# A change to a kernel

A Trainium2 kernel in raw Bass for eight cores. Each change is traced through the code before it is run; then its result is given, and at the end why.

## The inputs

From the reference program:

~~~python
D_MODEL = 1024
BATCH = 8
SEQ = 2048
DEPTH = 2
DEC_BATCH = 128
DEC_SEQ = 1
PAST_LEN = 16384
PAGE_SIZE = 128
D_A = D_MODEL
N_GROUPS_A = 4
CHUNK = 128
D_B = D_MODEL
CONV_W = 3
D_C = D_MODEL
POOL_WINDOWS = (2, 4, 8, 16)
N_GROUPS_C = len(POOL_WINDOWS)
G_C = D_C // N_GROUPS_C
POOL_BUF = max(POOL_WINDOWS) - 1
D_FF = 4 * D_MODEL
N_BRANCH = 3
ALPHA = float((2 * DEPTH) ** 0.25)
BETA = float((8 * DEPTH) ** -0.25)
LN_EPS = 1e-5
IN_SPLITS = (D_A, 2 * D_A, 2 * D_A + D_B, 2 * D_A + 2 * D_B, 2 * D_A + 3 * D_B, 2 * D_A + 3 * D_B + D_C)
D_IN = 2 * D_A + 3 * D_B + D_C + N_BRANCH * D_MODEL
kernel_name = "hybrid_gmlp_conv_pool_decoder_step"
def setup_inputs(seed: int = 0) -> dict:
    key = jax.random.key(seed)
    ks = jax.random.split(key, 24)
    f32 = jnp.float32
    nrm = lambda k, shape, s: (jax.random.normal(k, shape, f32) * s).astype(f32)
    return {
        'x_prompt': nrm(ks[0], (BATCH, SEQ, D_MODEL), 1.0),
        'x_sample': nrm(ks[1], (DEC_BATCH, DEC_SEQ, D_MODEL), 1.0),
        'state_conv': nrm(ks[2], (DEPTH, DEC_BATCH, CONV_W - 1, D_B), 1.0),
        'state_pool': nrm(ks[3], (DEPTH, DEC_BATCH, POOL_BUF, D_C), 1.0),
        'w_in': nrm(ks[4], (DEPTH, D_MODEL, D_IN), D_MODEL ** -0.5),
        'lnv_g': 1.0 + nrm(ks[5], (DEPTH, D_A), 0.02),
        'lnv_b': nrm(ks[6], (DEPTH, D_A), 0.02),
        'w_spatial': nrm(ks[7], (DEPTH, N_GROUPS_A, CHUNK, CHUNK), CHUNK ** -0.5),
        'b_spatial': 1.0 + nrm(ks[8], (DEPTH, N_GROUPS_A, CHUNK), 0.02),
        'w_proj_a': nrm(ks[9], (DEPTH, D_A, D_MODEL), BETA * D_A ** -0.5),
        'conv_w': nrm(ks[10], (DEPTH, CONV_W, D_B), CONV_W ** -0.5),
        'conv_b': nrm(ks[11], (DEPTH, D_B), 0.02),
        'w_proj_b': nrm(ks[12], (DEPTH, D_B, D_MODEL), BETA * D_B ** -0.5),
        'w_pool': nrm(ks[13], (DEPTH, N_GROUPS_C, G_C, G_C), G_C ** -0.5),
        'pool_scale': 0.5 + nrm(ks[14], (DEPTH, D_C), 0.1),
        'w_proj_c': nrm(ks[15], (DEPTH, D_C, D_MODEL), BETA * D_C ** -0.5),
        'w_o': nrm(ks[16], (DEPTH, D_MODEL, D_MODEL), BETA * D_MODEL ** -0.5),
        'ln1_g': 1.0 + nrm(ks[17], (DEPTH, D_MODEL), 0.02),
        'ln1_b': nrm(ks[18], (DEPTH, D_MODEL), 0.02),
        'w_ff1': nrm(ks[19], (DEPTH, D_MODEL, D_FF), D_MODEL ** -0.5),
        'w_ff2': nrm(ks[20], (DEPTH, D_FF, D_MODEL), BETA * D_FF ** -0.5),
        'ln2_g': 1.0 + nrm(ks[21], (DEPTH, D_MODEL), 0.02),
        'ln2_b': nrm(ks[22], (DEPTH, D_MODEL), 0.02),
    }
~~~

## The kernel

This version passes the check below. Parts that the changes do not touch are left out, as marked.

~~~python
import numpy as np
from contextlib import ExitStack
import concourse.bass as bass
import concourse.mybir as mybir
from concourse.bass_utils import run_bass_kernel_spmd
F32 = mybir.dt.float32
BF16 = mybir.dt.bfloat16
AF = mybir.ActivationFunctionType
ALU = mybir.AluOpType
D = 1024
DEPTH = 2
NCORE = 8
SEQ = 2048
NSAMP = 16
NPASS = 2
PT = SEQ // NPASS
SP_ = NSAMP
NTOK = PT + 128
NT128 = PT // 128
WT_S = [(0, 384), (384, 384), (768, 256 + SP_)]
WT_P = [(0, 512), (512, 512)]
ALPHA = float((2 * DEPTH) ** 0.25)
LN_EPS = 1e-5
POOL_W = (2, 4, 8, 16)
HALO = 16
NSLOT = 10
NFA = 4
NFB = 2
C_U, C_V, C_BG, C_CG, C_XB, C_XC, C_GATE = 0, 1024, 2048, 3072, 4096, 5120, 6144
PV_LNVG, PV_LNVB, PV_CW0, PV_CW1, PV_CW2, PV_CB, PV_PS = range(7)
NPV = 7
STEPS = [(l, p) for l in range(DEPTH) for p in range(NPASS)]
NSTEP = len(STEPS)
def has_samples(k):
    return STEPS[k][1] == 0
def n_tiles(k):
    return 9 if has_samples(k) else 8
def blocks(k):
    return WT_S if has_samples(k) else WT_P
def block_tiles(k, w):
    return list(range(3 * w, 3 * w + 3)) if has_samples(k) else list(range(4 * w, 4 * w + 4))
def block_of(k, i):
    return i // 3 if has_samples(k) else i // 4
def next_layer(k):
    l, p = STEPS[k]
    return l + 1 if p == NPASS - 1 and l + 1 < DEPTH else None
def tile_width(i):
    return 128 if i < NT128 else SP_
def merge_items(k):
    return [(jp, jj, w) for jp in range(4) for jj in range(2) for w in range(len(blocks(k)))]
class Counts:
    def __init__(self, nc, es, known):
        self.nc = nc
        self.es = es
        self.known = known
        self.table = {}
        self.sems = {}
        self.n = {}
    def sem(self, name):
        if name not in self.sems:
            self.sems[name] = self.es.enter_context(self.nc.semaphore(name))
        return self.sems[name]
    def up(self, name, *events):
        self.n[name] = self.n.get(name, 0) + 1
        for ev in events:
            self.table[ev] = (name, self.n[name])
        return self.sem(name), 1
    def landed(self, name, *events):
        self.n[name] = self.n.get(name, 0) + 16
        for ev in events:
            self.table[ev] = (name, self.n[name])
        return self.sem(name), 16
    def at(self, *ev):
        return self.known.get(ev, ("unknown", 1))
    def final(self, name):
        return self.known.get(("final", name), ("unknown", 1))
    def put(self, key, place):
        self.table[("place", key)] = place
    def place(self, key):
        return self.known.get(("place", key), 0)
    def close(self):
        for name in self.n:
            self.table[("final", name)] = (name, self.n[name])
        return self.table
class Seq:
    def __init__(self, e, counts):
        self.e = e
        self.counts = counts
        self.seen = {}
    def wait_ge(self, name, value):
        if self.seen.get(name, 0) < value:
            self.seen[name] = value
            self.e.wait_ge(self.counts.sem(name), value)
class Rotor:
    def __init__(self, n):
        self.n = n
        self.held = []
    def take(self, key):
        self.held.append(key)
        i = len(self.held) - 1
        return i % self.n, (self.held[i - self.n] if i >= self.n else None)
class Banks:
    def __init__(self):
        self.age = [0] * 8
        self.held = [None] * 8
        self.n = 0
    def take(self, banks, key):
        self.n += 1
        before = []
        for b in banks:
            self.age[b] = self.n
            if self.held[b] is not None and self.held[b] not in before:
                before.append(self.held[b])
            self.held[b] = key
        return banks[0], before
    def one(self, key):
        return self.take([min(range(8), key=lambda b: (self.age[b], b))], key)
    def two(self, key):
        q = min(range(4), key=lambda q: (max(self.age[2 * q], self.age[2 * q + 1]), q))
        return self.take([2 * q, 2 * q + 1], key)
    def keep(self, b):
        self.age[b] = self.age[b + 1] = 1 << 30
    def release(self, b):
        self.n += 1
        self.age[b] = self.age[b + 1] = self.n
# ... lines 126 to 146 left out
STAGE = stage_order()
STAGE_N = {key: n for n, key in enumerate(STAGE)}
def stage_row(key):
    return STAGE_N[key] % 2
def stage_before(key):
    n = STAGE_N[key]
    return STAGE[n - 2] if n >= 2 else None
def small_order():
    out = {}
    for k in range(NSTEP):
        for kind in ("v", 0, 2):
            for i in range(n_tiles(k)):
                out[(k, kind, i)] = len(out) % 8
    return out
SMALL = small_order()
# ... lines 162 to 184 left out
def write_program(known):
    nc = bass.Bass("TRN2", target_bir_lowering=False)
    es = ExitStack()
    C = Counts(nc, es, known)
    at, up, landed = C.at, C.up, C.landed
    def din(name, shape):
        return nc.dram_tensor(name, list(shape), F32, kind="ExternalInput").ap()
    def dout(name, shape):
        return nc.dram_tensor(name, list(shape), F32, kind="ExternalOutput").ap()
# ... lines 194 to 223 left out
    hx = nc.dram_tensor("hx", [NPASS, 9 * 128, D], F32, kind="Internal").ap()
    w_pp = nc.dram_tensor("w_pp", [DEPTH, D, D], BF16, kind="Internal").ap()
    def sb(name, shape, dt=F32):
        return es.enter_context(nc.sbuf_tensor(name, list(shape), dt))
    R = sb("R", [128, 9, D])
    T = sb("T", [128, 8, NTOK], BF16)
# ... lines 230 to 242 left out
    ident = sb("ident", [128, 128])
    identb = sb("identb", [128, 128], BF16)
    ones = sb("ones", [128, 128])
    maskt = sb("maskt", [128, 128])
# ... lines 247 to 262 left out
    ps = es.enter_context(nc.psum_tensor("ps", [128, 8 * 512], F32))
    hv = B2[:, :].rearrange("p (c t) -> p c t", c=8)
    xb = B2[:, :].rearrange("p (i d) -> p i d", i=9)
    mg = B1[:, 0:8 * NTOK].rearrange("p (c t) -> p c t", c=8)
    av = mg
    xh = B1[:, :].rearrange("p (i d) -> p i d", i=9)
    fold_view = xctm[:, :, :].rearrange("p a d -> p (a d)").rearrange("p (m n) -> p m n", m=8)
    def bank(key, a, n):
        b = C.place(key)
        return ps[:, b * 512 + a:b * 512 + a + n]
    def pv(l, v, c):
        i = (l * NPV + v) * 8 + c
        return pvec[:, i:i + 1]
    def unit(key):
        return ring[:, C.place(key), :, :]
    def dunit(key):
        s = min(C.place(key), NSLOT - 2)
        return ring[:, s:s + 2, :, :].rearrange("p a k n -> p (a k n)").rearrange("p (k n) -> p k n", k=8)
    def pool_state(key):
        return ring[:, C.place(key), :, :].rearrange("p k n -> p (k n)").rearrange("p (h d) -> p h d", h=2)
    def x_source(k, i):
        l, p = STEPS[k]
        if l == 0:
            return x_p[p * PT + i * 128:p * PT + (i + 1) * 128, :]
        return hx[p, i * 128:(i + 1) * 128, :]
    block = es.enter_context(nc.Block())
    @block.gpsimd
    def _(engine):
        q = Seq(engine, C)
        place = [0]
        held = [None] * NSLOT
        def slot(key):
            s = place[0] % NSLOT
            place[0] += 1
            if held[s] is not None:
                q.wait_ge(*at("used", held[s]))
            held[s] = key
            C.put(key, s)
            return s
        def load_unit(key, src):
            s = slot(key)
            engine.dma_start(out=ring[:, s, :, :], in_=src.rearrange("(kc p) n -> p kc n", p=128)).then_inc(
                *landed(f"weights_in_{s}", ("in", key)))
        def load_dunit(key, src):
            place[0] += place[0] % 2
            s = place[0] % NSLOT
            slot(key)
            slot(key)
            C.put(key, s)
            view = ring[:, s:s + 2, :, :].rearrange("p a k n -> p (a k n)").rearrange("p (k n) -> p k n", k=8)
            engine.dma_start(out=view, in_=src.rearrange("(kc p) n -> p kc n", p=128)).then_inc(
                *landed(f"weights_in_{s}", ("in", key)))
        def first_x(i):
            if i < NT128:
                engine.dma_start(out=xb[:, i, :], in_=x_p[i * 128:(i + 1) * 128, :]).then_inc(
                    *landed(f"x_in_{i}", ("xb", 0, i)))
            else:
                q.wait_ge(*at("rows zeroed"))
                engine.dma_start(out=xb[0:SP_, 8, :], in_=x_s[0:SP_, :]).then_inc(*landed(f"x_in_{i}", ("xb", 0, i)))
        def merge_loads(k, br, proj):
            l = STEPS[k][0]
            for jp in range(4):
                if br == 2:
                    q.wait_ge(*at("wpp", l, jp // 2))
                load_unit(("wproj", k, br, jp), proj[l, :, jp * 256:(jp + 1) * 256])
                c0 = C_GATE + br * D + jp * 256
                load_unit(("wgate", k, br, jp), w_in[l, :, c0:c0 + 256])
        def load_dunit_in_two(key, src):
            s = place[0] % NSLOT
            slot(key)
            slot(key)
            C.put(key, s)
            view = ring[:, s:s + 2, :, :].rearrange("p a k n -> p (a k n)").rearrange("p (k n) -> p k n", k=8)
            for n in range(2):
                engine.dma_start(out=view[:, :, n * 256:(n + 1) * 256],
                                 in_=src[:, n * 256:(n + 1) * 256].rearrange("(kc p) n -> p kc n", p=128)).then_inc(
                    *landed(f"weights_in_{s + n}", ("in", key, n)))
        first_x(0)
        for k in range(NSTEP):
# ... lines 342 to 380 left out
            for g in range(4):
# ... lines 382 to 389 left out
                if g == 1 and k + 1 < NSTEP:
                    q.wait_ge(*at("branch done", k, 2))
                    for i in range(n_tiles(k + 1)):
                        if STEPS[k + 1][0] > 0:
                            q.wait_ge(*at("stored", k - 1, i))
                        engine.dma_start(out=xb[:, i, :], in_=x_source(k + 1, i)).then_inc(
                            *landed(f"x_in_{i}", ("xb", k + 1, i)))
    @block.tensor
    def _(engine):
        q = Seq(engine, C)
        banks = Banks()
        def one(key):
            b, before = banks.one(key)
            for old in before:
                q.wait_ge(*at("taken", old))
            C.put(key, b)
            return b
        def two(key):
            b, before = banks.two(key)
            for old in before:
                q.wait_ge(*at("taken", old))
            C.put(key, b)
            return b
        def accumulate(out, pairs):
            n = len(pairs)
            for m, (a, b) in enumerate(pairs):
                ins = engine.matmul(out, a, b, start=m == 0, stop=m == n - 1)
            return ins
        def columns(b, a, n):
            return ps[:, b * 512 + a:b * 512 + a + n]
        def transpose_x(i):
            b = one(("xt", i))
            pt = ps[:, b * 512:(b + 1) * 512].bitcast(BF16)
            q.wait_ge(*at("setup"))
            q.wait_ge(*at("xb", 0, i))
            for c in range(8):
                ins = engine.transpose(pt[:, c * 128:(c + 1) * 128], xb[:, i, c * 128:(c + 1) * 128], identb[:, :])
            ins.then_inc(*up("pe_transposed", ("xt", i)))
        def transpose_rows(key, src):
            b = two(key)
            for c in range(8):
                ins = engine.transpose(columns(b, c * 128, 128), src[:, c * 128:(c + 1) * 128], ident[:, :])
            ins.then_inc(*up("pe_transposed", ("transposed", key)))
        def v_half(k, i, h, b):
            key = ("v", k, i)
            q.wait_ge(*at("x in T", k, i))
            if k == 0 and i < 4:
                q.wait_ge(*at("x in T low", k, i))
            wv = dunit(("wv", k, h))
            if k == 0 and h == 0:
                for n in range(2):
                    q.wait_ge(*at("in", ("wv", k, h), n))
                    ins = accumulate(columns(b, n * 256, 256),
                                     [(T[:, kc, i * 128:(i + 1) * 128], wv[:, kc, n * 256:(n + 1) * 256])
                                      for kc in range(8)])
                ins.then_inc(*up("pe_v", (key, h), *([("used", ("wv", k, h))] if i == n_tiles(k) - 1 else [])))
                return
            q.wait_ge(*at("in", ("wv", k, h)))
            ev = [(key, h)] + ([("used", ("wv", k, h))] if i == n_tiles(k) - 1 else [])
            accumulate(columns(b + h, 0, 512),
                       [(T[:, kc, i * 128:(i + 1) * 128], wv[:, kc, :]) for kc in range(8)]).then_inc(
                *up("pe_v", *ev))
        def v_tile(k, i, b=None):
            if b is None:
                b = two(("v", k, i))
                v_half(k, i, 0, b)
            else:
                banks.release(b)
            v_half(k, i, 1, b)
        def layer_sums(l):
            b = one(("sums", l))
            q.wait_ge(*at("masked", l))
            engine.matmul(columns(b, 0, 512), ones[:, :], stage[:, stage_row(("lcw", l)), 0:512], start=True,
                          stop=True).then_inc(*up("pe_sums", ("sums", l)))
        def conv_state(l):
            q.wait_ge(*at("conv state", l))
            transpose_rows(("cst", l), stage[:, stage_row(("cst", l)), :])
        def w_stationary(key, wkey, cc, src, k, w, sem, *ev):
            t0, n = blocks(k)[w]
            b = one(key)
            q.wait_ge(*at("in", wkey))
            wu = unit(wkey)
            accumulate(columns(b, 0, n),
                       [(wu[:, kc, cc * 128:(cc + 1) * 128], src[:, kc, t0:t0 + n]) for kc in range(8)]).then_inc(
                *up(sem, key, *ev))
        def merge(k, br):
            items = merge_items(k)
            nw = len(blocks(k))
            for t in range(len(items) + 2):
                if t < len(items):
# ... lines 480 to 491 left out
        def fold(k, h, m):
            wc = dunit(("wc", k, h))
            g, kk = m // 2, m % 2
            b = one(("fold", k, h, m))
            q.wait_ge(*at("wpT", k))
            q.wait_ge(*at("in", ("wc", k, h)))
            ev = [("used", ("wc", k, h))] if m == 7 else []
            accumulate(columns(b, 0, 512),
                       [(wpT[:, g * 2 + dd, kk * 128:(kk + 1) * 128], wc[:, g * 2 + dd, :]) for dd in range(2)]
                       ).then_inc(*up("pe_fold", ("fold", k, h, m), *ev))
        def x_stationary(key, wkeys, src, i, sem, *ev):
            b = two(key)
            for h in range(2):
                q.wait_ge(*at("in", wkeys[h]))
                wh = dunit(wkeys[h])
                ins = accumulate(columns(b + h, 0, 512),
                                 [(src[:, kc, i * 128:(i + 1) * 128], wh[:, kc, :]) for kc in range(8)])
            ins.then_inc(*up(sem, key, *ev))
        def pool_tile(k, i):
            l, p = STEPS[k]
# ... lines 512 to 515 left out
            q.wait_ge(*at("pool consts"))
            cur = xccar[:, :] if i == NT128 - 1 else xctm[:, C.place(("xc", k, i)), :]
            first = i == 0 and p == 0
            if i == 0:
                prev = xccar[:, :]
            else:
                prev = xccar[:, :] if i == NT128 else xctm[:, C.place(("xc", k, i - 1)), :]
            if i == NT128:
                q.wait_ge(*at("in", ("spool", k)))
                st = pool_state(("spool", k))
            for cc in range(8):
                g = cc // 2
                o = columns(b, cc * 128, n)
                cs = slice(cc * 128, (cc + 1) * 128)
                if i < NT128:
                    ins = engine.matmul(o, cur[:, cs], bands[:, g * 3 + (1 if first else 0), :], start=True, stop=first)
                    if not first:
                        ins = engine.matmul(columns(b, cc * 128, HALO), prev[:, cs], bands[:, g * 3 + 2, 0:HALO],
                                            start=False, stop=True)
                else:
                    engine.matmul(o, st[:, 0, cs], selb[:, 0, g, :], start=True, stop=False)
                    engine.matmul(o, st[:, 1, cs], selb[:, 1, g, :], start=False, stop=False)
                    ins = engine.matmul(o, cur[:, cs], i8wb[:, g, :], start=False, stop=True)
            ins.then_inc(*up("pe_pool", key, *([("used", ("spool", k))] if i == NT128 else [])))
        def ff1(k, g, j, w):
            for i in block_tiles(k, w):
                q.wait_ge(*at("h in T", k, i))
            ev = [("used", ("wf1", k, g, j // 2))] if j % 2 == 1 and w == len(blocks(k)) - 1 else []
            w_stationary(("f1", k, g, j, w), ("wf1", k, g, j // 2), j % 2, T, k, w, "pe_f1", *ev)
        def ff2(k, g, i):
            key = ("f2", k, g, i)
            pair = k == NSTEP - 1 and g == 3
            b = two(key)
            qs = (2, 3) if pair else (g,)
            for qq in qs:
                q.wait_ge(*at("squared", k, qq, block_of(k, i)))
            for h in range(2):
                pairs = []
                for qq, src in zip(qs, (av, hv)):
                    q.wait_ge(*at("in", ("wf2", k, qq, h)))
                    wf = dunit(("wf2", k, qq, h))
                    pairs += [(src[:, kc, i * 128:(i + 1) * 128], wf[:, kc, :]) for kc in range(8)]
                ev = [("used", ("wf2", k, qq, h)) for qq in qs] if i == n_tiles(k) - 1 else []
                accumulate(columns(b + h, 0, 512), pairs).then_inc(*up("pe_f2", (key, h), *ev))
        for k in range(NSTEP):
            l, p = STEPS[k]
            nt, nw = n_tiles(k), len(blocks(k))
            if k == 0:
                early = {}
                for i in range(3):
                    transpose_x(i)
                    early[i] = two(("v", 0, i))
                    banks.keep(early[i])
                    v_half(0, i, 0, early[i])
                transpose_x(3)
                for i in range(9):
                    if 5 <= i + 2 < 9:
                        transpose_x(i + 2)
                    v_tile(0, i, early.get(i))
                    if i == 2:
                        transpose_x(4)
                    if i == 7:
                        layer_sums(0)
            else:
                for i in range(nt):
                    v_tile(k, i)
            for cp in range(4):
                if k == 0 and cp == 1:
                    conv_state(0)
                if has_samples(k) and cp == 1:
                    q.wait_ge(*at("xhs", k))
                    transpose_rows(("xhs", k), stage[:, stage_row(("xhs", k)), :])
                if has_samples(k) and cp == 2:
                    q.wait_ge(*at("vn", k))
                    transpose_rows(("cvs", k), zsf[:, :, :].rearrange("p c t -> p (c t)"))
                for cc in range(2):
                    c = cp * 2 + cc
                    g = c // 2
                    for w in range(nw):
                        ev = [("used", ("wu", k, cp))] if cc == 1 and w == nw - 1 else []
                        w_stationary(("u", k, c, w), ("wu", k, cp), cc, T, k, w, "pe_u", *ev)
                        b = one(("sp", k, c, w))
                        tl = block_tiles(k, w)
                        q.wait_ge(*at("xh", k, tl[-1]))
                        q.wait_ge(*at("layer consts", l))
                        for i in tl:
                            if i < NT128:
                                ins = engine.matmul(columns(b, (i - tl[0]) * 128, 128), xh[:, i, c * 128:(c + 1) * 128],
                                                    WsT[:, g, :], start=True, stop=True)
                            else:
                                ins = engine.matmul(columns(b, (i - tl[0]) * 128, SP_), xh[:, 8, c * 128:(c + 1) * 128],
                                                    WsS[:, g, :], start=True, stop=True)
                        ins.then_inc(*up("pe_spatial", ("sp", k, c, w)))
            merge(k, 0)
            if p == 0:
# ... lines 611 to 613 left out
            for cp in range(4):
                if next_layer(k) and cp == 2:
                    layer_sums(next_layer(k))
                for cc in range(2):
                    c = cp * 2 + cc
                    for w in range(nw):
                        for kind in ("cg", "xb", "bg"):
                            ev = [("used", ("w" + kind, k, cp))] if cc == 1 and w == nw - 1 else []
                            w_stationary((kind, k, c, w), ("w" + kind, k, cp), cc, T, k, w, "pe_conv", *ev)
# ... lines 623 to 638 left out
            for t in range(nt):
                q.wait_ge(*at("merged", k, block_of(k, t)))
                ev = [("used", ("wo", k, h)) for h in range(2)] if t == nt - 1 else []
                x_stationary(("wos", k, t), [("wo", k, h) for h in range(2)], mg, t, "pe_wo", *ev)
            for w in range(nw):
                for j in range(8):
                    ff1(k, 0, j, w)
            for g in range(4):
                if g > 0:
                    for j in range(8):
                        for w in range(nw):
                            ff1(k, g, j, w)
                if k == NSTEP - 1 and g == 2:
                    continue
                for i in range(nt):
                    ff2(k, g, i)
    @block.scalar
    def _(engine):
        q = Seq(engine, C)
        rows = Rotor(NFA)
        xrows = Rotor(4)
        def f_row(key):
            s, old = rows.take(key)
            if old is not None:
                q.wait_ge(*at("fa free", old))
            C.put(("fa", key), s)
            return s
        def x_row(key):
            s, old = xrows.take(key)
            if old is not None and old[0] == "hrow" and old[2] == 0:
                q.wait_ge(*at("x row free", old))
            C.put(key, s)
            return s
        def to_stage(key, src, n=128):
            old = stage_before(key)
            if old is not None:
                q.wait_ge(*at("stage free", old))
            return engine.activation(out=stage[0:n, stage_row(key), :], in_=src, func=AF.Copy)
        def transposed_x(i):
            b = C.place(("xt", i))
            q.wait_ge(*at("xt", i))
            pt = ps[:, b * 512:(b + 1) * 512].bitcast(BF16)
            if i < 4:
                engine.activation(out=T[:, 4:8, i * 128:(i + 1) * 128],
                                  in_=pt.rearrange("p (c t) -> p c t", c=8)[:, 4:8, :],
                                  func=AF.Copy).then_inc(*up("act_x_in_T", ("x in T", 0, i)))
                return
            engine.activation(out=T[:, :, i * 128:(i + 1) * 128], in_=pt.rearrange("p (c t) -> p c t", c=8),
                              func=AF.Copy).then_inc(*up("act_x_in_T", ("x in T", 0, i), ("taken", ("xt", i))))
        def v_root(k, i):
            s = SMALL[(k, "v", i)]
            q.wait_ge(*at("v stats", k, i))
            q.wait_ge(*at("setup"))
            engine.activation(out=sm[:, s, 0:1], in_=mv[:, s, 1:2], func=AF.Sqrt, bias=epsb[:, :],
                              scale=1.0).then_inc(*up("act_root", ("v root", k, i)))
        def v_norm(k, i):
            key = ("v", k, i)
            s = SMALL[(k, "v", i)]
            q.wait_ge(*at("v scale", k, i))
            ev = [("taken", key)] if i < 8 else []
            engine.activation(out=xh[:, i, :], in_=bank(key, 0, 1024), func=AF.Identity, bias=sm[:, s, 2:3],
                              scale=sm[:, s, 1:2]).then_inc(*up("act_xh", ("xh", k, i), *ev))
            if i == 8:
                skey = ("xhs", k)
                if stage_before(skey):
                    q.wait_ge(*at("stage free", stage_before(skey)))
                engine.activation(out=stage[:, stage_row(skey), :], in_=bank(key, 0, 1024), func=AF.Identity,
                                  bias=sm[:, s, 2:3], scale=sm[:, s, 1:2]).then_inc(
                    *up("act_xh", ("xhs", k), ("taken", key)))
        def merge(k, br):
            for t, (jp, jj, w) in enumerate(merge_items(k)):
                n = blocks(k)[w][1]
                key = ("gate", k, br, t)
                s = f_row(key)
                q.wait_ge(*at(*key))
                engine.activation(out=fa[:, s, 0:n], in_=bank(key, 0, n), func=AF.Sigmoid).then_inc(
                    *up("act_gate", ("sigmoid", k, br, t), ("taken", key)))
        def fold(k, h, m):
            key = ("fold", k, h, m)
            if h == 1:
                q.wait_ge(*at("wpp", STEPS[k][0], 0))
            q.wait_ge(*at(*key))
            engine.activation(out=fold_view[:, m, :], in_=bank(key, 0, 512), func=AF.Copy).then_inc(
                *up("act_fold", ("folded", k, h, m), ("taken", key)))
        def norm_sums(k, gi, i):
            s = SMALL[(k, gi, i)]
            q.wait_ge(*at("summed", k, gi, i))
            engine.activation(out=sm[:, s, 2:3], in_=stat[:, s, 0:1], func=AF.Identity, scale=-1.0 / D).then_inc(
                *up("act_norm", ("mean", k, gi, i)))
            q.wait_ge(*at("mean", k, gi, i))
            engine.activation(out=mv[:, s, 1:2], in_=stat[:, s, 0:1], func=AF.Identity, bias=epsd[:, :],
                              scale=sm[:, s, 2:3]).then_inc(*up("act_norm", ("centre", k, gi, i)))
            x = x_row(("hrow", k, gi, i))
            engine.activation(out=xctm[:, x, :], in_=R[:, i, :], func=AF.Square, accum_out=stat[:, s, 1:2]).then_inc(
                *up("act_norm", ("squares", k, gi, i)))
        def norm_root(k, gi, i):
            s = SMALL[(k, gi, i)]
            q.wait_ge(*at("squares", k, gi, i))
            engine.activation(out=sm[:, s, 0:1], in_=stat[:, s, 1:2], func=AF.Sqrt, bias=mv[:, s, 1:2],
                              scale=1.0).then_inc(*up("act_norm", ("root", k, gi, i)))
        def half(k, i):
            q.wait_ge(*at("normed", k, 0, i))
            engine.activation(out=xctm[:, C.place(("hrow", k, 0, i)), :], in_=R[:, i, :], func=AF.Copy).then_inc(
                *up("act_half", ("half", k, i)))
        def relu(k, g, j, w):
            n = blocks(k)[w][1]
            key = ("f1", k, g, j, w)
            s = f_row(key)
            q.wait_ge(*at(*key))
            engine.activation(out=fa[:, s, 0:n], in_=bank(key, 0, n), func=AF.Relu).then_inc(
                *up("act_relu", ("relu", k, g, j, w)))
        for k in range(NSTEP):
# ... lines 751 to 768 left out
            if has_samples(k):
# ... lines 770 to 773 left out
                for c in range(8):
                    ev = [("vn", k), ("taken", key), ("stage free", key)] if c == 7 else []
                    engine.activation(out=zsf[:, c, 0:SP_], in_=bank(key, c * 128, SP_), func=AF.Identity,
                                      bias=pv(l, PV_LNVB, c), scale=pv(l, PV_LNVG, c)).then_inc(*up("act_vn", *ev))
                key = ("cvs", k)
                q.wait_ge(*at("transposed", key))
                to_stage(key, ps[0:SP_, C.place(key) * 512:C.place(key) * 512 + 1024], SP_).then_inc(
                    *up("act_rows", ("rows", key), ("taken", key)))
            merge(k, 0)
            if p == 0:
# ... lines 784 to 786 left out
            for c in range(8):
                for w in range(nw):
# ... lines 789 to 792 left out
                    q.wait_ge(*at(*key))
                    engine.activation(out=fa[:, s, 0:n], in_=bank(key, 0, n), func=AF.Copy).then_inc(
                        *up("act_cg", ("c gate", k, c, w), ("taken", key)))
                    q.wait_ge(*at("z", k, c, w))
                    zi = C.place(("z", k, c, w))
                    engine.activation(out=fa[:, s, 0:mm], in_=zbuf[:, zi, 0:mm], func=AF.Identity,
                                      bias=pv(l, PV_CB, c), scale=pv(l, PV_CW0, c)).then_inc(
                        *up("act_tap", ("tap", k, c, w)))
                    if mm < n:
                        q.wait_ge(*at("z sample", k, c))
                        engine.activation(out=fa[:, s, mm:n], in_=zsb[:, c, :, 0], func=AF.Identity,
                                          bias=pv(l, PV_CB, c), scale=pv(l, PV_CW0, c)).then_inc(
                            *up("act_tap", ("tap sample", k, c)))
# ... lines 806 to 810 left out
            for t in range(nt + 1):
                if t == 1:
                    key = ("cro", k)
                    q.wait_ge(*at("transposed", key))
                    to_stage(key, ps[0:SP_ + 2, C.place(key) * 512:C.place(key) * 512 + 1024], SP_ + 2).then_inc(
                        *up("act_rows", ("rows", key), ("taken", key)))
                if t < nt:
                    key = ("xcp", k, t)
# ... lines 819 to 825 left out
                    q.wait_ge(*at(*key))
                    engine.activation(out=cur, in_=bank(key, 0, 1024), func=AF.Copy).then_inc(
                        *up("act_xc", ("xc", k, t), *([] if extra else [("taken", key)])))
                    if extra:
                        to_stage(("xco", k), bank(key, 0, 1024)).then_inc(
                            *up("act_rows", ("rows", ("xco", k)), ("taken", key)))
                if t >= 1:
                    i = t - 1
# ... lines 834 to 837 left out
                    engine.activation(out=hv[:, :, i * 128:i * 128 + n],
                                      in_=bank(key, 0, 1024).rearrange("p (c t) -> p c t", c=8)[:, :, 0:n],
                                      func=AF.Copy).then_inc(*up("act_pooled", ("taken", key), *ev))
            merge(k, 2)
            end = nt - 1
# ... lines 843 to 869 left out
    def _(engine):
# ... lines 871 to 878 left out
        engine.memset(R[:, 8, :], 0.0)
        engine.memset(xb[:, 8, :], 0.0).then_inc(*up("dve_setup", ("rows zeroed",)))
        engine.tensor_copy(out=identb[:, :], in_=ident[:, :]).then_inc(*up("dve_setup", ("setup",)))
        def v_stats(k, i):
            key = ("v", k, i)
            s = SMALL[(k, "v", i)]
            b = C.place(key)
            for h in range(2):
                q.wait_ge(*at(key, h))
                engine.bn_stats(out=stat[:, s, h * 6:(h + 1) * 6], in_=ps[:, (b + h) * 512:(b + h + 1) * 512]).then_inc(
                    *up("dve_v", ("v halves", k, i)))
            q.wait_ge(*at("v halves", k, i))
            engine.bn_aggr(out=mv[:, s, :], in_=stat[:, s, :]).then_inc(*up("dve_v", ("v stats", k, i)))
        def v_scale(k, i):
            s = SMALL[(k, "v", i)]
            q.wait_ge(*at("v root", k, i))
            engine.reciprocal(out=sm[:, s, 1:2], in_=sm[:, s, 0:1]).then_inc(*up("dve_v", ("v recip", k, i)))
            q.wait_ge(*at("v recip", k, i))
            engine.scalar_tensor_tensor(out=sm[:, s, 2:3], in0=mv[:, s, 0:1], scalar=-1.0, in1=sm[:, s, 1:2],
                                        op0=ALU.mult, op1=ALU.mult).then_inc(*up("dve_v", ("v scale", k, i)))
        def masks(l):
            st = stage[:, stage_row(("lcw", l)), 0:512].rearrange("p (g t) -> p g t", g=4)
            q.wait_ge(*at("layer loads", l))
            q.wait_ge(*at("mask"))
            for g in range(4):
                ins = engine.tensor_tensor(out=st[:, g, :], in0=st[:, g, :], in1=maskt[:, :], op=ALU.mult)
            ins.then_inc(*up("dve_layer", ("masked", l)))
            q.wait_ge(*at("masked", l))
            engine.tensor_copy(out=WsT[:, :, :], in_=st)
            for g in range(4):
                engine.tensor_scalar(out=WsS[:, g, :], in0=ident[:, 0:SP_], scalar1=ws00[:, g:g + 1], scalar2=None,
                                     op0=ALU.mult)
        def layer_sums(l):
# ... lines 912 to 915 left out
            for c in range(8):
                g = c // 2
                engine.scalar_tensor_tensor(out=Bias2[:, c, :], in0=bank(key, g * 128, 128), scalar=pv(l, PV_LNVB, c),
                                            in1=bs3[:, g, :], op0=ALU.mult, op1=ALU.add)
                ins = engine.scalar_tensor_tensor(out=Bias2s[:, c:c + 1], in0=ws00[:, g:g + 1],
                                                  scalar=pv(l, PV_LNVB, c), in1=bs0[:, g:g + 1],
                                                  op0=ALU.mult, op1=ALU.add)
            ins.then_inc(*up("dve_layer", ("layer consts", l), ("taken", key), ("stage free", ("lcw", l)),
                             ("stage free", ("lcb", l))))
        def conv_state(l):
            key = ("cst", l)
            q.wait_ge(*at("transposed", key))
            for c in range(8):
                ins = engine.tensor_copy(out=zsb[:, c, :, 0:2],
                                         in_=bank(key, c * 128, 2 * SP_).rearrange("p (b k) -> p b k", k=2))
            ins.then_inc(*up("dve_layer", ("taken", key), ("stage free", key)))
        def f_row(key):
            s, _old = frows.take(key)
            return s
        def merge(k, br):
            for t, (jp, jj, w) in enumerate(merge_items(k)):
                t0, n = blocks(k)[w]
                j = jp * 2 + jj
                key = ("proj", k, br, t)
                s = C.place(("fa", ("gate", k, br, t)))
                q.wait_ge(*at("sigmoid", k, br, t))
                q.wait_ge(*at(*key))
                ev = [("taken", key), ("fa free", ("gate", k, br, t))]
                if br == 0:
                    engine.tensor_tensor(out=mg[:, j, t0:t0 + n], in0=fa[:, s, 0:n], in1=bank(key, 0, n),
# ... lines 946 to 967 left out
        def fold(k, h, m):
            key = ("fold", k, h, m)
            if h == 1:
                q.wait_ge(*at("wpp", STEPS[k][0], 0))
            q.wait_ge(*at(*key))
            engine.tensor_copy(out=fold_view[:, m, :], in_=bank(key, 0, 512)).then_inc(
                *up("dve_fold", ("folded", k, h, m), ("taken", key)))
        def conv_block(k, c, w):
            l, p = STEPS[k]
            t0, n = blocks(k)[w]
            m = min(n, PT - t0)
            s = C.place(("fa", ("cg", k, c, w)))
            zi, _old = zrows.take((k, c, w))
            C.put(("z", k, c, w), zi)
            xkey = ("xb", k, c, w)
            q.wait_ge(*at("c gate", k, c, w))
            q.wait_ge(*at(*xkey))
            engine.tensor_tensor(out=zbuf[:, zi, 2:2 + m], in0=fa[:, s, 0:m], in1=bank(xkey, 0, m), op=ALU.mult).then_inc(
                *up("dve_z", ("z body", k, c, w), *([("taken", xkey)] if m == n else [])))
            if w > 0:
                zp, mp = (zi - 1) % 3, blocks(k)[w - 1][1]
# ... lines 989 to 1001 left out
            if m < n:
                engine.tensor_tensor(out=zsb[:, c, :, 2], in0=fa[:, s, m:n], in1=bank(xkey, m, n - m),
                                     op=ALU.mult).then_inc(*up("dve_z", ("z sample", k, c), ("taken", xkey)))
                q.wait_ge(*at("z sample", k, c))
                engine.tensor_copy(out=zsf[:, c, 0:SP_], in_=zsb[:, c, :, 2]).then_inc(
# ... lines 1007 to 1029 left out
            engine.tensor_tensor(out=hv[:, c, t0:t0 + n], in0=fa[:, s, 0:n], in1=bank(bkey, 0, n), op=ALU.mult).then_inc(
                *up("dve_conv", ("taken", bkey), ("fa free", ("cg", k, c, w)), *ev))
        def norm_sum(k, gi, i):
            key = ("wos", k, i) if gi == 0 else ("f2", k, 3, i)
            s = SMALL[(k, gi, i)]
            acc = stat[:, s, 0:1]
            if gi == 0:
                q.wait_ge(*at("R", k, i))
                q.wait_ge(*at(*key))
                engine.scalar_tensor_tensor(out=R[:, i, :], in0=R[:, i, :], scalar=ALPHA, in1=bank(key, 0, 1024),
                                            op0=ALU.mult, op1=ALU.add, accum_out=acc).then_inc(
                    *up("dve_norm", ("summed", k, gi, i), ("taken", key)))
            else:
                q.wait_ge(*at("added", k, 1 if k == NSTEP - 1 else 2, i))
                q.wait_ge(*at(key, 1))
                engine.scalar_tensor_tensor(out=R[:, i, :], in0=bank(key, 0, 1024), scalar=1.0, in1=R[:, i, :],
                                            op0=ALU.mult, op1=ALU.add, accum_out=acc).then_inc(
                    *up("dve_norm", ("summed", k, gi, i), ("taken", key)))
        def norm_center(k, gi, i):
            s = SMALL[(k, gi, i)]
            key = ("ln", k, gi, i)
            if i < 2 and gi == 0:
                q.wait_ge(*at("stage free", stage_before(key)))
            q.wait_ge(*at("ln in", STEPS[k][0]))
            q.wait_ge(*at("mean", k, gi, i))
            engine.scalar_tensor_tensor(out=stage[:, stage_row(key), :], in0=R[:, i, :], scalar=sm[:, s, 2:3],
                                        in1=lnbc[:, gi, :], op0=ALU.add, op1=ALU.mult).then_inc(
                *up("dve_norm", ("centered", k, gi, i)))
        def norm_scale(k, gi, i):
            s = SMALL[(k, gi, i)]
            key = ("ln", k, gi, i)
            q.wait_ge(*at("root", k, gi, i))
            engine.reciprocal(out=sm[:, s, 1:2], in_=sm[:, s, 0:1]).then_inc(*up("dve_norm", ("recip", k, gi, i)))
            q.wait_ge(*at("recip", k, gi, i))
            engine.scalar_tensor_tensor(out=R[:, i, :], in0=stage[:, stage_row(key), :], scalar=sm[:, s, 1:2],
                                        in1=lnbc[:, gi + 1, :], op0=ALU.mult, op1=ALU.add).then_inc(
                *up("dve_norm", ("normed", k, gi, i), ("stage free", key)))
        def product(k, g, j, w):
            t0, n = blocks(k)[w]
            key = ("f1", k, g, j, w)
            s = C.place(("fa", key))
            out = hv if k == NSTEP - 1 and g == 3 else av
            q.wait_ge(*at("relu", k, g, j, w))
            ev = [("squared", k, g, w)] if j == 7 else []
            engine.tensor_tensor(out=out[:, j, t0:t0 + n], in0=fa[:, s, 0:n], in1=bank(key, 0, n), op=ALU.mult).then_inc(
                *up("dve_square", ("taken", key), ("fa free", key), *ev))
        for k in range(NSTEP):
            l, p = STEPS[k]
            nt, nw = n_tiles(k), len(blocks(k))
            if k == 0:
                for i in range(4):
                    key = ("xt", i)
                    q.wait_ge(*at(*key))
                    q.wait_ge(*at("x in T", 0, i))
                    pt = ps[:, C.place(key) * 512:(C.place(key) + 1) * 512].bitcast(BF16)
                    engine.tensor_copy(out=T[:, 0:4, i * 128:(i + 1) * 128],
                                       in_=pt.rearrange("p (c t) -> p c t", c=8)[:, 0:4, :]).then_inc(
                        *up("dve_x_in_T", ("x in T low", 0, i), ("taken", key)))
                for i in range(9):
                    v_stats(0, i)
                    v_scale(0, i)
                    if i == 6:
                        masks(0)
                    if i == 7:
                        layer_sums(0)
            else:
                for t in range(nt + 1):
                    if t < nt:
                        v_stats(k, t)
                    if t >= 1:
                        v_scale(k, t - 1)
            for c in range(8):
                if k == 0 and c == 2:
                    conv_state(0)
                for w in range(nw):
                    t0, n = blocks(k)[w]
                    m = min(n, PT - t0)
                    skey, ukey = ("sp", k, c, w), ("u", k, c, w)
                    f = f_row(skey)
                    q.wait_ge(*at(*skey))
                    nb = m // 128
                    engine.scalar_tensor_tensor(out=fb[:, f, 0:m].rearrange("p (j t) -> p j t", j=nb),
                                                in0=bank(skey, 0, m).rearrange("p (j t) -> p j t", j=nb),
                                                scalar=pv(l, PV_LNVG, c),
                                                in1=Bias2[:, c:c + 1, :].to_broadcast([128, nb, 128]),
                                                op0=ALU.mult, op1=ALU.add).then_inc(
                        *up("dve_spatial", *([("taken", skey), ("spatial", k, c, w)] if m == n else [])))
                    if m < n:
                        engine.scalar_tensor_tensor(out=fb[:, f, m:n], in0=bank(skey, m, n - m),
                                                    scalar=pv(l, PV_LNVG, c),
                                                    in1=Bias2s[:, c:c + 1].to_broadcast([128, SP_]),
                                                    op0=ALU.mult, op1=ALU.add).then_inc(
                            *up("dve_spatial", ("taken", skey), ("spatial", k, c, w)))
                    q.wait_ge(*at("spatial", k, c, w))
                    q.wait_ge(*at(*ukey))
                    engine.tensor_tensor(out=hv[:, c, t0:t0 + n], in0=fb[:, f, 0:n], in1=bank(ukey, 0, n),
                                         op=ALU.mult).then_inc(
                        *up("dve_spatial", ("taken", ukey), *([("branch", k, 0, w)] if c == 7 else [])))
            if p == 0:
                pool_weights(k)
# ... lines 1130 to 1171 left out
            for g in range(4):
# ... lines 1173 to 1178 left out
                for i in range(nt):
                    key = ("f2", k, g, i)
                    q.wait_ge(*at(key, 1))
                    if g == 0:
                        q.wait_ge(*at("normed", k, 0, i))
                        engine.scalar_tensor_tensor(out=R[:, i, :], in0=R[:, i, :], scalar=ALPHA, in1=bank(key, 0, 1024),
                                                    op0=ALU.mult, op1=ALU.add).then_inc(
                            *up("dve_residual", ("taken", key), ("added", k, g, i)))
                    else:
                        q.wait_ge(*at("added", k, g - 1, i))
                        engine.tensor_tensor(out=R[:, i, :], in0=R[:, i, :], in1=bank(key, 0, 1024), op=ALU.add).then_inc(
                            *up("dve_residual", ("taken", key), ("added", k, g, i)))
            pair = k == NSTEP - 1
            for t in range(nt + 1):
# ... lines 1193 to 1201 left out
    def _(engine):
        q = Seq(engine, C)
        def stage_load(key, dst, src, sem, *ev):
            old = stage_before(key)
            if old is not None:
                q.wait_ge(*at("stage free", old))
            engine.dma_start(out=dst, in_=src).then_inc(*landed(sem, *ev))
        def layer_loads(l):
            kw, kb = ("lcw", l), ("lcb", l)
            stage_load(kw, stage[:, stage_row(kw), 0:512], wsT_d[l, :, :], "layer_in")
            stage_load(kb, stage[:, stage_row(kb), 0:512], bsbc_d[l, :, :], "layer_in")
            engine.dma_start(out=ws00[:, :], in_=ws00_d[l, :, :]).then_inc(*landed("layer_in"))
            engine.dma_start(out=bs0[:, :], in_=bs0_d[l, :, :]).then_inc(*landed("layer_in", ("layer loads", l)))
        def conv_load(l):
            key = ("cst", l)
            stage_load(key, stage[0:2 * SP_, stage_row(key), :],
                       sconv[l, 0:SP_, :, :].rearrange("b k d -> (b k) d"), "conv_state_in", ("conv state", l))
        def row_out(key, out, n0, n1, *ev):
            q.wait_ge(*at("rows", key))
            engine.dma_start(out=out, in_=stage[n0:n1, stage_row(key), :]).then_inc(
                *landed(f"stage_out_{stage_row(key)}", *ev))
        def load_R(k, i):
            engine.dma_start(out=R[:, i, :], in_=x_source(k, i)).then_inc(*landed(f"residual_in_{i}", ("R", k, i)))
        def x_to_T(k, i):
            q.wait_ge(*at("xb", k, i))
            engine.dma_start_transpose(out=T[:, :, i * 128:(i + 1) * 128], in_=xb[:, i, :]).then_inc(
                *landed(f"T_in_{i}", ("x in T", k, i)))
        def h_to_T(k, i):
            q.wait_ge(*at("half", k, i))
            q.wait_ge(*at("x read", k, block_of(k, i)))
            engine.dma_start_transpose(out=T[:, :, i * 128:(i + 1) * 128],
                                       in_=xctm[:, C.place(("hrow", k, 0, i)), :]).then_inc(
                *landed(f"T_in_{i}", ("h in T", k, i), ("x row free", ("hrow", k, 0, i))))
        engine.dma_start(out=ident[:, :], in_=c_ident).then_inc(*landed("ident_in", ("ident",)))
        for k in range(NSTEP):
            l, p = STEPS[k]
            nt = n_tiles(k)
            if k == 0:
                q.wait_ge(*at("xb", 0, 2))
                engine.dma_start(out=maskt[:, :], in_=c_mask).then_inc(*landed("mask_in", ("mask",)))
                engine.dma_start(out=pvec[:, :], in_=pvec_d).then_inc(*landed("pvec_in", ("pvec",)))
# ... lines 1243 to 1320 left out
def build_nc():
    _first, known = write_program({})
    nc, again = write_program(known)
    assert again == known
    return nc
_CACHE = {}
def _get_nc():
    if "nc" not in _CACHE:
        _CACHE["nc"] = build_nc()
    return _CACHE["nc"]
# ... lines 1331 to 1376 left out
~~~

## The check

Each version is built for the chip and then run in the instruction-level simulator with its race detector on. The run must end, and the outputs must be finite and agree with the reference within bounds. A version can fail by a data race, a semaphore race, a deadlock, NaN or inf, wrong values, a read of memory that it has not written, or a refusal by the build. The simulator fills memory that was never written with NaN and refuses most reads of bytes that still belong to an earlier tile.

## Change 1, to the kernel above

~~~diff
--- before.py
+++ after.py
@@ -433,8 +433,6 @@
         def v_half(k, i, h, b):
             key = ("v", k, i)
             q.wait_ge(*at("x in T", k, i))
-            if k == 0 and i < 4:
-                q.wait_ge(*at("x in T low", k, i))
             wv = dunit(("wv", k, h))
             if k == 0 and h == 0:
                 for n in range(2):
@@ -564,6 +562,12 @@
                 early = {}
                 for i in range(3):
                     transpose_x(i)
+                    if i == 0:
+                        spin = one(("spin",))
+                        for m in range(8):
+                            ins = engine.matmul(columns(spin, 0, 512), identb[:, :], xb[:, 0, 0:512], start=True,
+                                                stop=True)
+                        ins.then_inc(*up("pe_spin", ("taken", ("spin",))))
                     early[i] = two(("v", 0, i))
                     banks.keep(early[i])
                     v_half(0, i, 0, early[i])
@@ -678,11 +682,6 @@
             b = C.place(("xt", i))
             q.wait_ge(*at("xt", i))
             pt = ps[:, b * 512:(b + 1) * 512].bitcast(BF16)
-            if i < 4:
-                engine.activation(out=T[:, 4:8, i * 128:(i + 1) * 128],
-                                  in_=pt.rearrange("p (c t) -> p c t", c=8)[:, 4:8, :],
-                                  func=AF.Copy).then_inc(*up("act_x_in_T", ("x in T", 0, i)))
-                return
             engine.activation(out=T[:, :, i * 128:(i + 1) * 128], in_=pt.rearrange("p (c t) -> p c t", c=8),
                               func=AF.Copy).then_inc(*up("act_x_in_T", ("x in T", 0, i), ("taken", ("xt", i))))
         def v_root(k, i):
@@ -1077,14 +1076,6 @@
             l, p = STEPS[k]
             nt, nw = n_tiles(k), len(blocks(k))
             if k == 0:
-                for i in range(4):
-                    key = ("xt", i)
-                    q.wait_ge(*at(*key))
-                    q.wait_ge(*at("x in T", 0, i))
-                    pt = ps[:, C.place(key) * 512:(C.place(key) + 1) * 512].bitcast(BF16)
-                    engine.tensor_copy(out=T[:, 0:4, i * 128:(i + 1) * 128],
-                                       in_=pt.rearrange("p (c t) -> p c t", c=8)[:, 0:4, :]).then_inc(
-                        *up("dve_x_in_T", ("x in T low", 0, i), ("taken", key)))
                 for i in range(9):
                     v_stats(0, i)
                     v_scale(0, i)
~~~

### Trace

1. The diff, hunk by hunk.
 - `v_half`: removes the wait on `("x in T low", k, i)` for k == 0, i < 4.
 - PE prologue: after `transpose_x(0)`, takes one PSUM bank under key `("spin",)`, issues eight 512-column matmuls of `identb` by `xb[:, 0, 0:512]`, and adds semaphore `pe_spin`. All later bank choices may shift.
 - `transposed_x`: removes the half copy for i < 4. The Scalar engine now copies all eight chunks into `T` and raises `("taken", ("xt", i))`.
 - Vector k == 0: removes the loop that copied `T[:, 0:4, ...]`, with its waits on `xt` and `x in T` and semaphore `dve_x_in_T`.

2. Is `T` complete before the first v matmul? `v_half` waits `at("x in T", k, i)`, then reads `T[:, kc, ...]` for kc 0..7. That event now belongs to `activation(out=T[:, :, i * 128:(i + 1) * 128], ...)`, which writes all eight chunks. For i = 0 the wait is `act_x_in_T` >= 1, for i = 3 it is 4, for i = 8 it is 9. Only the Scalar engine raises that semaphore, once per tile. The activation reads 1024 bf16 columns, one 2 KiB bank, exactly as for i >= 4. The removed wait has nothing left to protect.

3. Does any waiter still name a removed event? In the printed code, `"x in T low"` was waited on only in `v_half` and raised only in the removed Vector loop. `("taken", ("xt", i))` for i < 4 is now raised by the activation under the same key. An event without a producer would turn into a wait on the semaphore `unknown`; no printed line asks for one. The Scalar main loop's start (lines 751 to 768) and the inside of PE `merge` are left out and not changed by the diff.

4. Bank allocation by hand, new version.
 - xt0: `one` gives bank 0, age 1. Spin: bank 1, age 2.
 - v0: pair maxima are 2, 0, 0, 0, so banks 2,3, then `keep`.
 - xt1: bank 4, age 4. v1: pair maxima are 2, kept, 4, 0, so banks 6,7, kept.
 - xt2: bank 5, age 6. v2: pair 0 has maximum 2, pair 2 has 6, so banks 0,1. `before` is xt0 and spin; both are waited for.
 - xt3: bank 4 (age 4) is the oldest, so `taken xt1` is waited for.
 - Releases: banks 2,3 get age 9, banks 6,7 get 10, banks 0,1 get 11.
 - xt4: bank 5 (age 6), waits for xt2. xt5: bank 4 (age 8), waits for xt3. v3: pair 1, waits for v0.
 - xt6: bank 6 (age 10), waits for v1. v4: pair 0, waits for v2.

5. Could the new wait of xt3 on `taken xt1` close a cycle? Tracing the old order: xt0 bank 0, v0 banks 2,3, xt1 bank 1, v1 banks 4,5, xt2 bank 6, v2 banks 0,1, which waited for xt0 and xt1. So the old PE already needed tile 1 copied before v2's first half, earlier than xt3, and the old Vector copy in turn needed `x in T` 1 from the Scalar engine. The Scalar stream therefore reaches `transposed_x(1)` without anything later on the PE. Old xt3 took bank 7 freely; old xt4, xt5, v3, xt6 and v4 waited for xt2, xt3, v0, v1 and v2, the same as in step 4. From there the two allocations differ only by a renaming of banks. No cycle appears.

6. Does the spin wait hang? `one` records `held[1] = ("spin",)`, and `two(("v", 0, 2))` asks `at("taken", ("spin",))`. The event is written by `up("pe_spin", ("taken", ("spin",)))` with value 1, attached to the eighth matmul, which precedes the wait in the same PE stream. It depends on nothing later, so the wait ends.

7. Are the spin operands legal and written? `transpose_x(0)` has just waited for `setup`, raised by the copy into `identb`, and for `("xb", 0, 0)`, raised when the DMA into row 0 lands at 16. Both operands are bf16: the transposes of `xb` by `identb` into a bf16 view show it. K is 128, M 128, N 512 fp32, one bank, within the limit the Trainium skill states for a matmul output. Every matmul has `start=True`, so the result is overwritten, not accumulated on unwritten PSUM; nobody reads bank 1 before v2 writes it, again with `start=True` on its first matmul.

8. Bank conflicts near the spin. While bank 1 is written, the Scalar engine may read bank 0 (xt0): another bank. Eight writes of bank 1 come from one engine on one row tile; the Trainium skill says TensorE matmuls start and complete in program order. v2's second half writes bank 1 after the `pe_spin` wait. v2's first half writes bank 0 after `taken xt0`, which is the completed full copy.

9. Does the new read of `xb` row 0 collide with a later write of `B2`? `hv` aliases it, and the Vector engine writes `hv[:, c, t0:t0 + n]` after waiting on `pe_spatial` and `pe_u`. Those matmuls stand behind the PE's own wait on `pe_spin` >= 1. The read is over long before.

10. What did the removed Vector loop order besides `T`? Without it the Vector engine reaches `v_stats(0, 0)` sooner. For h = 0 it waits `pe_v` >= 1, then reads bank 2. The PE meanwhile writes banks 4, 6, 5, 0 and then 3; bank 2 is not rewritten until v3, which waits for `taken` v0. For h = 1, `pe_v` >= 4 covers bank 3 after three early halves. For the first eight tiles the `stat`, `mv` and `sm` slots are distinct through `SMALL` (tile 8 takes slot 0 again), each read after its own semaphore. `masks(0)` at i == 6 has its own waits on `layer loads` and `mask`. The Scalar reads of xt banks 0, 4, 5 and the Vector reads of v banks fall in different banks whenever they overlap, since a reuse passes through `taken`.

11. Later overwriting of `T`: `h_to_T` waits `half` and `x read`, an event whose producer is unprinted; its matmuls come after PE waits on `act_x_in_T`, so the Scalar writes of `T` chunks 0..3 precede it as chunks 4..7 did.

12. Weighing. Every removed wait goes with the removed writer, and the taken-over event names match. The riskiest new access is the spin write to bank 1, which v2 reuses; `q.wait_ge(*at("taken", old))` in `two` closes it with `pe_spin`. The spin result is discarded, so values stay as they were. What remains open is only an unprinted waiter on the removed event, which nothing shown suggests. The forecast is a pass: a PE warm-up plus a move of copy work to the Scalar engine.

Verdict before the run: it passes the check (chance of passing: 93 in 100).

### Result

The version passed the check. It also gave the right result on a Trainium2 chip.

## Why change 1 passed

A near version failed with a data race:

~~~text
PsumBankConflict: PSUM bank conflict (core 0): DVE READ(ps) and the earlier Activation READ(ps) both use PSUM bank 0, partitions 0-31, and nothing orders them: the earlier instruction is Activation instruction #1 and engine DVE is only synchronized with Activation instructions through #0.
Prior Instruction I-16306 : ACT Activation out=[dt.bfloat16@T_set+4608:[[9216, 128], [1152, 4], [1, 128]]] in=[dt.bfloat16@ps_set+512:[[8192, 128], [1, 512]], 0, 1, 0] func=ActivationFunctionType.Copy  update:S[act_x_in_T]++1
Current Instruction I-19380 : DVE TensorCopy out=[dt.bfloat16@T_set:[[9216, 128], [1152, 4], [1, 128]]] in=[dt.bfloat16@ps_set:[[8192, 128], [1, 512]]]  update:S[dve_x_in_T]++1
~~~

From that version to this one:

~~~diff
--- before.py
+++ after.py
@@ -434,6 +434,4 @@
             key = ("v", k, i)
             q.wait_ge(*at("x in T", k, i))
-            if k == 0 and i < 4:
-                q.wait_ge(*at("x in T low", k, i))
             wv = dunit(("wv", k, h))
             if k == 0 and h == 0:
@@ -565,4 +563,10 @@
                 for i in range(3):
                     transpose_x(i)
+                    if i == 0:
+                        spin = one(("spin",))
+                        for m in range(8):
+                            ins = engine.matmul(columns(spin, 0, 512), identb[:, :], xb[:, 0, 0:512], start=True,
+                                                stop=True)
+                        ins.then_inc(*up("pe_spin", ("taken", ("spin",))))
                     early[i] = two(("v", 0, i))
                     banks.keep(early[i])
@@ -679,9 +683,4 @@
             q.wait_ge(*at("xt", i))
             pt = ps[:, b * 512:(b + 1) * 512].bitcast(BF16)
-            if i < 4:
-                engine.activation(out=T[:, 4:8, i * 128:(i + 1) * 128],
-                                  in_=pt.rearrange("p (c t) -> p c t", c=8)[:, 4:8, :],
-                                  func=AF.Copy).then_inc(*up("act_x_in_T", ("x in T", 0, i), ("taken", ("xt", i))))
-                return
             engine.activation(out=T[:, :, i * 128:(i + 1) * 128], in_=pt.rearrange("p (c t) -> p c t", c=8),
                               func=AF.Copy).then_inc(*up("act_x_in_T", ("x in T", 0, i), ("taken", ("xt", i))))
@@ -1078,11 +1077,4 @@
             nt, nw = n_tiles(k), len(blocks(k))
             if k == 0:
-                for i in range(4):
-                    key = ("xt", i)
-                    q.wait_ge(*at(*key))
-                    pt = ps[:, C.place(key) * 512:(C.place(key) + 1) * 512].bitcast(BF16)
-                    engine.tensor_copy(out=T[:, 0:4, i * 128:(i + 1) * 128],
-                                       in_=pt.rearrange("p (c t) -> p c t", c=8)[:, 0:4, :]).then_inc(
-                        *up("dve_x_in_T", ("x in T low", 0, i)))
                 for i in range(9):
                     v_stats(0, i)
~~~

The easiest place to break was the PSUM bank that holds `("xt", i)` for the first four tiles. Two engines reading one bank with nothing to order the reads is the danger, and no byte need be overwritten.

In the near version the Vector loop waits only on `q.wait_ge(*at(*key))`, and the Scalar half copy waits on the same transpose event. Nothing orders the two reads. The message names them: `I-16306`, the Activation reading `ps_set+512`, and `I-19380`, the TensorCopy reading `ps_set`, both in bank 0, partitions 0-31. The PSUM skill page agrees that two different engines on one bank and quadrant collide, reads against reads included.

The kernel before the change was protected by `q.wait_ge(*at("x in T", 0, i))` in the Vector loop. The changed version drops that loop, so the bank has one reader: `engine.activation(out=T[:, :, i * 128:(i + 1) * 128], ...)`. That read also raises `("taken", ("xt", i))`, so the PE rewrites the bank only after it. In the near version `taken` was raised by the Activation, which does not wait for the Vector read, a further gap (not run).

The spin matmuls use bank 1, and `two(("v", 0, 2))` waits for `taken` of `("spin",)` before reusing it.

The trace in hindsight. The forecast was right. Step 2 decided it, with step 10: the Scalar engine writes all eight chunks of `T` and is the only reader of each transposed bank. Neither step says that the removed `x in T` wait kept two readers of one bank apart.

The recount confirms the banks of steps 4 and 5, spin on bank 1, v2 on banks 0 and 1, xt3 on bank 4, and `pe_v` at 4 for the second half of v0.

Step 3 rested on left-out lines for an unseen waiter on `x in T low`, and step 2 on the unprinted order of the `transposed_x` calls. The passing run settles both doubts, and step 5's deadlock question.

To carry over. When a copy out of PSUM is split between the Scalar and Vector engines or joined again, check that two engines' reads of one bank are ordered, and that the `taken` event is raised by the last reader.
